# A change to a kernel

A Trainium2 kernel in Tile. Each change is traced through the code before it is run; then its result is given, and at the end why.

## The inputs

From the reference program:

~~~python
D_MODEL = 1024
BATCH = 1
SEQ = 256
DEPTH = 2
N_BRANCH = 4
BRANCH_W = D_MODEL // 4
POOL_WINDOWS = (2, 4, 8, 16)
POOL_GW = BRANCH_W // len(POOL_WINDOWS)
CONV_W = 3
DA_HEADS = 4
DA_HEAD_DIM = BRANCH_W // (2 * DA_HEADS)
DA_V_DIM = 2 * DA_HEAD_DIM
ROPE_THETA = 10000.0
Q_BLOCK = 128
SG_CHUNK = 128
SG_GROUPS = 4
SG_GW = BRANCH_W // SG_GROUPS
N_GROUPS = 4
EXPERTS_PER_GROUP = 4
N_EXPERTS = N_GROUPS * EXPERTS_PER_GROUP
TOP_K = 2
EXPERT_HIDDEN = 256
IN_COLS = BRANCH_W + 3 * BRANCH_W + 3 * BRANCH_W + 2 * BRANCH_W + N_BRANCH * D_MODEL
LN_EPS = 1e-5
NEG_INF = -1e30
DEEPNORM_ALPHA = (2 * DEPTH) ** 0.25
DEEPNORM_BETA = (8 * DEPTH) ** -0.25
kernel_name = 'hybrid_gated_pool_conv_diffattn_sgmlp_hmoe'
_drawn_inputs = setup_inputs
def setup_inputs(seed: int = 0) -> dict:
    key = jax.random.key(seed)
    ks = jax.random.split(key, 32)
    f32 = jnp.float32
    L = DEPTH
    def nrm(k, shape, scale):
        return jax.random.normal(k, shape, f32) * scale
    return {
        'x': nrm(ks[0], (BATCH, SEQ, D_MODEL), 1.0),
        'w_in': nrm(ks[1], (L, D_MODEL, IN_COLS), D_MODEL ** -0.5),
        'pool_w': nrm(ks[2], (L, len(POOL_WINDOWS), POOL_GW, POOL_GW), POOL_GW ** -0.5),
        'pool_scale': 1.0 + nrm(ks[3], (L, BRANCH_W), 0.02),
        'conv_w': nrm(ks[4], (L, CONV_W, BRANCH_W), CONV_W ** -0.5),
        'lam_q1': nrm(ks[5], (L, DA_HEAD_DIM), 0.1),
        'lam_k1': nrm(ks[6], (L, DA_HEAD_DIM), 0.1),
        'lam_q2': nrm(ks[7], (L, DA_HEAD_DIM), 0.1),
        'lam_k2': nrm(ks[8], (L, DA_HEAD_DIM), 0.1),
        'subln_g': 1.0 + nrm(ks[9], (L, DA_V_DIM), 0.02),
        'sg_ln_g': 1.0 + nrm(ks[10], (L, BRANCH_W), 0.02),
        'sg_ln_b': nrm(ks[11], (L, BRANCH_W), 0.02),
        'sg_w': nrm(ks[12], (L, SG_GROUPS, SG_CHUNK, SG_CHUNK), SG_CHUNK ** -0.5),
        'sg_b': 1.0 + nrm(ks[13], (L, SG_GROUPS, SG_CHUNK), 0.02),
        'w_branch': nrm(ks[14], (L, N_BRANCH, BRANCH_W, D_MODEL), BRANCH_W ** -0.5),
        'w_o': nrm(ks[15], (L, D_MODEL, D_MODEL), D_MODEL ** -0.5 * DEEPNORM_BETA),
        'ln1_g': 1.0 + nrm(ks[16], (L, D_MODEL), 0.02),
        'ln1_b': nrm(ks[17], (L, D_MODEL), 0.02),
        'w_rg': nrm(ks[18], (L, D_MODEL, N_GROUPS), D_MODEL ** -0.5),
        'b_rg': nrm(ks[19], (L, N_GROUPS), 0.01),
        'w_re': nrm(ks[20], (L, N_GROUPS, D_MODEL, EXPERTS_PER_GROUP), D_MODEL ** -0.5),
        'b_re': nrm(ks[21], (L, N_GROUPS, EXPERTS_PER_GROUP), 0.01),
        'w_gate': nrm(ks[22], (L, N_EXPERTS, D_MODEL, EXPERT_HIDDEN), D_MODEL ** -0.5),
        'w_up': nrm(ks[23], (L, N_EXPERTS, D_MODEL, EXPERT_HIDDEN), D_MODEL ** -0.5),
        'w_down': nrm(ks[24], (L, N_EXPERTS, EXPERT_HIDDEN, D_MODEL), EXPERT_HIDDEN ** -0.5 * DEEPNORM_BETA),
        'ln2_g': 1.0 + nrm(ks[25], (L, D_MODEL), 0.02),
        'ln2_b': nrm(ks[26], (L, D_MODEL), 0.02),
    }
def setup_inputs(seed=0):
    import zlib
    import numpy as np
    out = dict(_drawn_inputs(seed))
    spreads = {}
    factors = {'pool_scale': 8.0,
     'lam_q1': 3.562,
     'lam_k1': 3.184,
     'lam_q2': 3.397,
     'lam_k2': 6.155,
     'subln_g': 7.321,
     'sg_ln_g': 31.405,
     'sg_ln_b': 29.984,
     'sg_b': 21.436,
     'b_rg': 6.313,
     'b_re': 25.624}
    for name, (base, spread) in spreads.items():
        noise = np.random.default_rng([zlib.crc32(name.encode()), seed]).standard_normal(out[name].shape)
        drawn = base * np.exp(spread * noise) if base else spread * noise
        out[name] = __import__('jax').numpy.asarray(drawn.astype(out[name].dtype))
    for name, factor in factors.items():
        out[name] = (out[name] * factor).astype(out[name].dtype)
    return out
~~~

## The kernel

This version passes the check below. Parts that the changes do not touch are left out, as marked.

~~~python
import math
from contextlib import ExitStack, nullcontext
import numpy as np
import concourse.bass as bass
import concourse.tile as tile
from concourse import mybir
from concourse._compat import with_exitstack
F32 = mybir.dt.float32
F32R = mybir.dt.float32r
BF16 = mybir.dt.bfloat16
I32 = mybir.dt.int32
AF = mybir.ActivationFunctionType
OP = mybir.AluOpType
AX = mybir.AxisListType
L = 2
S = 256
D = 1024
P = 128
KD = D // P
ALPHA = (2 * L) ** 0.25
EPS = 1e-5
# ... lines 22 to 28 stand in the diff
NP = NE // 2
CYCLE = RAW + SPL
FIRST = CYCLE + 3
WARM = 10
FIRST_E = 33
C_COS, C_SIN, C_RC, C_IOTA, C_ODD, C_ID, C_REV, C_15 = 0, 256, 512, 544, 800, 802, 930, 934
C_N = 950
W_PS, W_CW, W_SB, W_R, W_WS, W_PW, W_G1, W_B1 = 0, 2, 8, 12, 172, 684, 940, 948
W_N = 956
# ... lines 38 to 44 stand in the diff
            if bi % 2 == 0:
                n.append(("b", br, {0: 1, 3: 2}[br], half))
    n += [("o", kh, half) for kh in range(2) for half in range(2)]
    n += [("g", e, kh) if kh < 2 else ("d", e) for e in range(NE) for kh in range(3)]
    return n
@with_exitstack
def trunk(ctx: ExitStack, tc: tile.TileContext, x, xT, wu, rows, brow, lnp, cst, ut, out):
    nc = tc.nc
    V, A, G, T = nc.vector, nc.scalar, nc.gpsimd, nc.tensor
# ... lines 54 to 56 left out
    raw_p = ctx.enter_context(tc.tile_pool(name="raw", bufs=RAW))
    sp_p = ctx.enter_context(tc.tile_pool(name="sp", bufs=SPL))
    mp = ctx.enter_context(tc.tile_pool(name="mp", bufs=1))
    big = ctx.enter_context(tc.tile_pool(name="big", bufs=1))
    sm = ctx.enter_context(tc.tile_pool(name="sm", bufs=2))
# ... lines 62 to 65 left out
    def nm(s):
        uid[0] += 1
        return f"{s}{uid[0]}"
    def f32(ap):
        return ap.bitcast(F32)
    def split(src, hi, lo, eng=V):
        A.copy(hi, src)
        eng.tensor_tensor(lo, src, f32(hi), op=OP.subtract)
    def psum():
        return ps_mm.tile([P, 512], F32, tag="mm", name=nm("mm"))
    def psumd():
        return ps_dn.tile([P, 512], F32, tag="dn", name=nm("dn"))
    def psum2():
        return [psumd(), psumd()]
    def psums():
        return ps_sm.tile([P, 512], F32, tag="sm", name=nm("ps"))
    class Unit:
        def __init__(self, l, i, pieces=1, raw=None):
            self.raw = raw if raw is not None else raw_p.tile([P, 2048], F32, tag="raw", name=nm("raw"))
            for q in range(pieces):
# ... lines 86 to 105 stand in the diff
            hi, lo = self.half(q)
            return [(hi[:, i * w:(i + 1) * w], lo[:, i * w:(i + 1) * w]) for i in range(k)]
    def begin():
# ... lines 109 to 122 stand in the diff
    pw_ = psumd()
# ... lines 124 to 133 stand in the diff
    G.memset(oneb, 1.0)
    onef = cp.tile([P, P], F32, name="onef")
    G.memset(onef, 1.0)
    cos = cs[:, C_COS:C_COS + 256]
    sin = cs[:, C_SIN:C_SIN + 256]
    rc = cs[:, C_RC:C_RC + 32].rearrange("p (j t) -> p j t", j=2)
    iota = cs[:, C_IOTA:C_IOTA + 256]
    ident = cs[:, C_ID:C_ID + 128]
# ... lines 142 to 145 left out
    G.tensor_copy(identb, ident)
    maskb = utb[:, 1, :]
    idr = cp.tile([P, P], F32R, name="idr")
    G.tensor_copy(idr, ident)
    def rstd_of(var, n, tag):
        v = sm.tile([P, n], F32, tag=tag + "v", name=nm("v"))
        V.tensor_scalar(v, var, EPS, None, op0=OP.add)
# ... lines 153 to 156 left out
        for _ in range(3):
# ... lines 158 to 167 left out
    def three(ps, pairs, first=True, last=True):
        n = len(pairs) * 3
        i = 0
        for ah, al, bh, bl in pairs:
            for a, b in ((ah, bh), (al, bh), (ah, bl)):
                T.matmul(ps, a, b, start=(first and i == 0), stop=(last and i == n - 1))
                i += 1
    def stats(src, tag, w):
        st = sm.tile([P, len(src), 6], F32, tag=tag + "st", name=nm("st"))
        for i, s_ in enumerate(src):
# ... lines 178 to 183 left out
    HS = [slice(0, 512), slice(512, 1024)]
    def load_norm(l, i):
        r = []
        for j in range(2):
            r.append(mp.tile([P, D], F32, tag="gate", bufs=2, name=nm("lnp")))
            nc.sync.dma_start(r[j], lnp[l, i + j].partition_broadcast(P))
        return r
    def tr4(src, t, half, ks=range(4)):
# ... lines 192 to 195 left out
    def row_to_channels(src, dst, t, half, ks=range(4)):
        A.copy(dst[:, half * 4 + ks[0]:half * 4 + ks[-1] + 1, t * P:(t + 1) * P], tr4(src, t, half, ks))
    def row_to_parts(src, hi, lo, t, half):
        d = (slice(None), slice(half * 4, half * 4 + 4), slice(t * P, (t + 1) * P))
        split(tr4(src, t, half), hi[d], lo[d])
    class Norm:
# ... lines 202 to 216 left out
        def all(self):
            for _ in range(3):
# ... lines 219 to 222 left out
        def scale(self, xs, g, src):
            return V.scalar_tensor_tensor(xs, src, self.mv[:, 0:1], g, op0=OP.subtract, op1=OP.mult)
        def shift(self, xs, b):
            return V.scalar_tensor_tensor(xs, xs, self.y[:, 0:1], b, op0=OP.mult, op1=OP.add)
    class Router:
# ... lines 228 to 231 left out
        def first(self, s_, src, w):
# ... lines 233 to 247 left out
        def choose(self):
# ... lines 249 to 254 left out
            self.m, o = yield from self.first("1", self.l5, 5)
# ... lines 256 to 262 left out
            self.m2, self.o2 = yield from self.first("2", e2, 4)
# ... lines 264 to 273 left out
        def gate(self):
# ... lines 275 to 277 left out
            A.activation(ge, self.l5[:, 0, :], AF.Exp, bias=ngm, accum_out=gsum)
            d = self.new("d", [4])
            V.tensor_tensor(d, self.m2, self.m[:, 1:], op=OP.subtract)
# ... lines 281 to 286 left out
            A.activation(ed, dm, AF.Exp)
# ... lines 288 to 302 left out
            V.tensor_tensor(self.gh[:, :, 1], self.g16, f32(self.gh[:, :, 0]), op=OP.subtract)
            yield
    def step(gen, n=1):
        for _ in range(n):
# ... lines 307 to 319 left out
    def expert_act(ps, gate, si=None):
        si = si or act_tile()
        A.activation(si, ps[:, 0:256], AF.Silu)
        V.scalar_tensor_tensor(si, ps[:, 256:512], gate, si, op0=OP.mult, op1=OP.mult)
        return si
    def parts_of(ps, yy=None):
        yy = parts_tile() if yy is None else yy
        split(ps, yy[:, 0], yy[:, 1])
        return yy
    def tail(l, x_in, mhi, mlo, rw, wg, sw, unit, last):
        tks = [slice(0, P), slice(P, 2 * P)]
# ... lines 331 to 334 left out
        xh = big.tile([P, 2, D], F32R, tag="thi", name=nm("xh"))
        xl = big.tile([P, 2, D], F32R, tag="tlo", name=nm("xl"))
        po = [[psum(), psum()] for _ in range(2)]
        wo = {}
        for kh in range(2):
            for half in range(2):
                u = unit()
                wo[kh, half] = u.views(0, 2) + u.views(1, 2)
        feed = [(e, j) for p in range(NP + 1) for e, j in
                ([(2 * p + i, j) for j in range(2) for i in range(2)] if p < NP else [])
                + ([(2 * p - 2 + i, 2) for i in range(2)] if p else [])]
        at = {f_: i for i, f_ in enumerate(feed)}
        us = []
        limit = len(feed) + (0 if last else 4)
        def look(n):
# ... lines 350 to 356 stand in the diff
                    if i in (8, 9):
                        r = two[0][:, (i - 8) * 2048:(i - 7) * 2048]
                    elif i == 10:
                        r = big.tile([P, 2048], F32, tag="acc", name=nm("w1"))
                    else:
                        r = None if (i if i < 8 else i - FIRST) % CYCLE in range(RAW) else sp_p.tile([P, 2048], F32, tag="sp", name=nm("wr"))
                    us.append(Unit(l, FIRST_E + 3 * feed[i][0] + feed[i][1], raw=r))
        two = []
        def raw(e, j):
            i = at[e, j]
            look(min(i + FIRST, FIRST + 8) if i < 11 else i + CYCLE)
            return us[i].raw
        def out_part(t, kh, half):
            three(po[t][half], [(mhi[:, 4 * kh + k, tks[t]], mlo[:, 4 * kh + k, tks[t]], *wo[kh, half][k]) for k in range(4)],
                  first=(kh == 0), last=(kh == 1))
        quarter = {}
        def out_quarter(t, half, q):
            c = slice(q * 256, (q + 1) * 256)
            quarter[q] = (po[t][half] if q == 0 else psumd())[:, :256]
            three(quarter[q], [(mhi[:, 4 * kh + k, tks[t]], mlo[:, 4 * kh + k, tks[t]], wo[kh, half][k][0][:, c], wo[kh, half][k][1][:, c])
                                      for kh in range(2) for k in range(4)])
        def res(t, half, st, qs=(0, 1)):
            c = slice(half * 512 + qs[0] * 256, half * 512 + qs[-1] * 256 + 256)
            ps = po[t][half] if len(qs) == 2 else quarter[qs[0]]
            V.scalar_tensor_tensor(x1[:, t, c], x1[:, t, c], ALPHA, ps, op0=OP.mult, op1=OP.add)
            for q in qs:
                V.bn_stats(st[:, 2 * half + q, :], x1[:, t, half * 512 + q * 256:half * 512 + (q + 1) * 256])
        def parts(t, half, n_):
            xs = x1[:, t, HS[half]]
            A.activation(xs, xs, AF.Identity, bias=n_.nmr, scale=n_.y)
            split(xs, xh[:, t, HS[half]], xl[:, t, HS[half]], G)
        def logits(lg, t, ks):
            for k in ks:
                T.matmul(lg, rT[:, k, tks[t]], wg[:, k, 0:20], start=(k == 0), stop=(k == KD - 1))
        Q = [mp.tile([P, NE, CAP], F32R, tag="qk", bufs=2, name=nm("Q")) for _ in range(2)]
# ... lines 392 to 405 left out
        def gather(c, k, t):
            if xg[c] is None:
                xg[c] = mp.tile([P, KD, 512], F32, tag="T16b" if c == 0 else "T16a", name=nm("xg"))
            if t == 0:
                pgs[k] = psumd() if c or k in (4, 6) else psums() if k == 5 else psum()
            for i, xx in enumerate((xh, xl)):
                T.matmul(pgs[k], xx[:, t, k * P:(k + 1) * P], Q[t][:, 8 * c:8 * c + 8, :].rearrange("p e s -> p (e s)"),
                         start=(t == 0 and i == 0), stop=(t == 1 and i == 1))
        def gathered(c, k):
            g_, b_ = rw[:, W_G1 + k:W_G1 + k + 1], rw[:, W_B1 + k:W_B1 + k + 1]
            if k % 2 == 0:
                A.activation(xg[c][:, k, :], pgs[k], AF.Identity, bias=b_, scale=g_)
# ... lines 418 to 420 left out
        def keep_warm(q, n, ps):
            for _ in range(n):
                T.matmul(ps, idr, q[:, 0:8, :].rearrange("p e s -> p (e s)"), start=True, stop=True)
        with manual():
# ... lines 425 to 438 left out
            parts(0, 0, n0)
            parts(0, 1, n0)
# ... lines 441 to 443 left out
            step(c0, 2)
# ... lines 445 to 466 left out
            step(c1, 2)
            n1.offset()
            parts(1, 0, n1)
            parts(1, 1, n1)
# ... lines 471 to 487 left out
            key = sm.tile([P, 16], F32, tag="key", name=nm("key"))
# ... lines 489 to 491 left out
            def slot_gates():
# ... lines 493 to 497 left out
                for j in range(2):
                    r = slice(j * CAP, (j + 1) * CAP)
                    V.tensor_reduce(gs[r, :], gp[r, :, 2 * j:2 * j + 2], axis=AX.X, op=OP.add)
            def counts():
# ... lines 502 to 504 left out
                V.scalar_tensor_tensor(key, cn, 16.0, down15, op0=OP.mult, op1=OP.add)
                V.max(top[:, 0:8], key)
# ... lines 507 to 510 left out
            def spare(i, base, q, gt):
                oh = sm.tile([P, 16], F32, tag="oh", name=nm("oh"))
                V.tensor_scalar(oh, key, top[:, i:i + 1], None, op0=OP.is_equal)
                for t in range(2):
                    sg = sm.tile([P, 2], F32, tag="osg", name=nm("osg"))
                    for j, v in enumerate((rts[t].s16, rts[t].g16)):
# ... lines 517 to 521 left out
            def fetch(i, ww, wd):
                eu = nc.values_load(ei[0:1, i:i + 1], engines=(mybir.EngineType.SP,), min_val=l * NU + FIRST_E,
                                    max_val=l * NU + FIRST_E + 45)
                for j, w in enumerate((ww[:, 0:2048], ww[:, 2048:4096], wd)):
                    nc.sync.dma_start(w, wu[bass.ds(eu + j, 1)].rearrange("a p c -> p (a c)"))
            def gu(p, kh, ps):
                w = [raw(2 * p + j, kh) for j in range(2)]
                for k in range(4):
                    for j in range(2):
                        c = (p % 4) * P + j * CAP
                        T.matmul(ps[j * CAP:(j + 1) * CAP, :], xg[p // 4][:, 4 * kh + k, c:c + CAP],
                                 w[j][:, k * 512:(k + 1) * 512], start=(kh == 0 and k == 0), stop=(kh == 1 and k == 3))
            def down(p, aT, pd, halves=(0, 1)):
                w = [raw(2 * p + j, 2) for j in range(2)]
                for half in halves:
                    for k in range(2):
                        for j in range(2):
                            c = slice(j * CAP, (j + 1) * CAP)
                            T.matmul(pd[half][c, :], aT[:, k, c], w[j][:, k * 1024 + half * 512:k * 1024 + (half + 1) * 512],
                                     start=(k == 0), stop=(k == 1))
            def scatter(p, qt, yy, halves=(0, 1), ts=(0, 1)):
                for half in halves:
                    for t in ts:
                        for i in range(2):
                            T.matmul(acc[t][half], qt[:, tks[t]], yy[half][:, i], start=(p == 0 and i == 0), stop=(p == NP - 1 and i == 1))
            def residual_parts(t):
                hl = big.tile([P, 2, D], F32R, tag="acc", name=nm("hl"))
                A.mul(hl[:, 0], x1[:, t, :], ALPHA)
                V.scalar_tensor_tensor(hl[:, 1], x1[:, t, :], ALPHA, f32(hl[:, 0]), op0=OP.mult, op1=OP.subtract)
                return hl
            def residual_mm(t, hl):
                for half in range(2):
                    for i in range(2):
                        T.matmul(acc[t][half], idr, hl[:, i, HS[half]], start=False, stop=False)
            def start(p):
                ps = psums()
                gu(p, 0, ps)
                return ps
            def turn(p, si, qt=None, aT=None, tp=None):
                tp = psums() if tp is None else tp
                for t in range(2):
                    T.transpose(tp[:, tks[t]], f32(Q[t][:, 2 * p:2 * p + 2, :].rearrange("p e s -> p (e s)")), ident)
# ... lines 564 to 566 left out
                A.copy(aT, tp[:, S:].rearrange("p (j q) -> p j q", j=2))
                qt = qt or slots_tile()
                A.copy(qt, tp[:, :S])
                return qt, aT
            def end(p, ps, si=None):
                gu(p, 1, ps)
                return expert_act(ps, gs[:, p:p + 1], si)
# ... lines 574 to 577 left out
            ps = start(0)
            gu(0, 1, ps)
            slot_gates()
            si = expert_act(ps, gs[:, 0:1])
# ... lines 582 to 588 left out
            todo = None
            more = {1: (0, 1, 2, 3), 2: (4, 5, 6, 7)}
            def pair(p, si, todo, ps=None):
                ps = ps or start(p + 1)
                qt, aT = turn(p, si)
                if todo:
                    scatter(*todo)
                si = end(p + 1, ps)
# ... lines 597 to 601 left out
            si, todo = pair(0, si, None)
            acc = [[psum(), psum()] for _ in range(2)]
            for p in range(1, 4):
                si, todo = pair(p, si, todo)
# ... lines 606 to 608 left out
            oo = big.tile([P, 1040], F32, tag="tlo", name=nm("oo"))
# ... lines 610 to 613 left out
            wd = big.tile([P, 2048], F32, tag="thi", name=nm("od"))
        with tc.If(most > 16 * CAP + 15):
            fetch(0, ww, wd)
        with manual():
            hl = residual_parts(0)
            si, todo = pair(4, si, todo)
            residual_mm(0, hl)
            hl = residual_parts(1)
            si, todo = pair(5, si, todo)
            residual_mm(1, hl)
            gb2 = big.tile([P, 2, D], F32, tag="acc", name=nm("lnp"))
            nc.sync.dma_start(gb2, lnp[l, 2:4].partition_broadcast(P))
# ... lines 626 to 631 stand in the diff
        def turn6():
            return turn(6, si, qt=qt)[1]
        def end6():
            end(7, ps, si7)
        def out6(aT, half):
            pd = {half: psumd()}
            down(6, aT, pd, (half,))
            parts_of(pd[half], yy[half])
# ... lines 640 to 656 stand in the diff
            y = mp.tile([P, 2, D], F32, tag="T16a", name=nm("y"))
# ... lines 658 to 668 stand in the diff
            def done(t, half):
                if last:
                    nc.sync.dma_start(out[t * P:(t + 1) * P, HS[half]], y[:, t, HS[half]])
                else:
                    row_to_parts(y, nhi, nlo, t, half)
            def scale(n_, t, half):
                n_.scale(y[:, t, HS[half]], gb2[:, 0, HS[half]], acc[t][half])
            def shift(n_, t, half):
# ... lines 677 to 687 left out
            if last:
                sq = sm.tile([P, 6], F32, tag="sq", name=nm("sq"))
                mv = sq[:, 4:6]
                for half in range(2):
                    A.activation(y[:, 1, HS[half]], acc[1][half], AF.Identity, accum_out=sq[:, half:half + 1])
# ... lines 693 to 696 left out
                for half in range(2):
                    A.activation(y[:, 1, HS[half]], acc[1][half], AF.Square, bias=nmu, accum_out=sq[:, 2 + half:3 + half])
                scale(n0, 0, 0)
                for half in range(2):
                    ys = y[:, 1, HS[half]]
                    A.activation(ys, acc[1][half], AF.Identity, bias=nmu)
                    G.tensor_tensor(ys, ys, gb2[:, 0, HS[half]], op=OP.mult)
# ... lines 704 to 707 left out
                A.mul(ys, ys, n0.y)
# ... lines 709 to 712 left out
                done(0, 1)
                G.tensor_tensor(ys, ys, gb2[:, 1, HS[0]], op=OP.add)
                n1.newton()
                n1.newton()
                shift(n1, 1, 0)
                done(1, 0)
                shift(n1, 1, 1)
                done(0, 0)
                done(1, 1)
# ... lines 722 to 731 stand in the diff
        return None if last else (x2d, nhi, nlo, us[len(feed):])
    def overflow(topi, counts, spare, fetch, ww, wd, oo, q, gt, x1, acc, pair):
        tks = [slice(0, P), slice(P, 2 * P)]
        rows4 = [slice(j * MORE, (j + 1) * MORE) for j in range(4)]
        xs = oo[:, 0:256].rearrange("p (k s) -> p k s", k=KD)
        xt = oo[:, 256:512]
        su = oo[:, 512:576]
        si = oo[:, 576:704]
        aT = oo[:, 704:768].rearrange("p (k s) -> p k s", k=2)
        yq = sp_p.tile([P, 1280], F32R, tag="sp", name=nm("yq"))
        yo = yq[:, 0:1024].rearrange("p (i b c) -> p i b c", i=2, b=2)
        qt = yq[:, 1024:1280]
        def chunk(i, base, pair=None):
# ... lines 745 to 750 left out
            A.copy(xt, pg)
            if pair:
                at = pair[0]()
            tp = psumd()[:, :S]
            for t in range(2):
                T.transpose(tp[:, tks[t]], q[t], ident)
            V.tensor_copy(qt, tp)
            tp = psumd()[:, :S]
            for h in range(2):
                T.transpose(tp[:, tks[h]], xt[:, tks[h]], ident)
            A.copy(xs.rearrange("p (j h) s -> p h j s", h=2), tp.rearrange("p (h j s) -> p h j s", h=2, j=4))
            gp = psumd()[:, :1]
            for t in range(2):
                T.matmul(gp, q[t], gt[:, t:t + 1], start=(t == 0), stop=(t == 1))
            g_ = sm.tile([P, 1], F32, tag="og", name=nm("og"))
# ... lines 766 to 772 stand in the diff
            for k in range(KD):
                for j in range(4):
                    T.matmul(ps[rows4[j]], xs[:, k, :], wv[:, k, j], start=(k == 0), stop=(k == KD - 1))
            A.activation(su, ps[:, 0, :], AF.Silu)
            V.scalar_tensor_tensor(si.rearrange("p (b c) -> p b c", b=2), ps[:, 1:2, :].to_broadcast([P, 2, 64]), g_[:, 0:1],
# ... lines 778 to 783 stand in the diff
                r = slice(b * 64, b * 64 + 64)
                A.copy(aT[r], tp[r].rearrange("p (k b s) -> p b k s", k=2, b=2)[:, b])
            if pair:
                pair[3]()
            pd = psumd()[:, :256]
            for k in range(2):
                for j in range(4):
                    T.matmul(pd[rows4[j], :], aT[:, k, :], wd[:, k * 1024 + j * 256:k * 1024 + (j + 1) * 256],
                             start=(k == 0), stop=(k == 1))
            for b in range(2):
                A.mul(yo[:, 0, b], pd, odd[:, b:b + 1])
                V.scalar_tensor_tensor(yo[:, 1, b], pd, odd[:, b:b + 1], f32(yo[:, 0, b]), op0=OP.mult, op1=OP.subtract)
            if pair:
                pair[4]()
            for t in range(2):
                for half in range(2):
                    r = slice(half * 64, half * 64 + 64)
                    for i_ in range(2):
                        T.matmul(acc[t][half], qt[r, tks[t]], yo[r, i_].rearrange("p b c -> p (b c)"), start=False, stop=False)
# ... lines 803 to 816 left out
                    experts(i + 1)
        with tc.If(counts[0] > 16 * CAP + 15) as c:
            with manual():
                chunk(0, CAP, pair)
            with tc.If(counts[1] > 16 * CAP + 15):
                past(counts[0], 0, CAP + MORE)
                experts(1)
        with c.Else(), manual():
# ... lines 825 to 831 stand in the diff
        nxt_u = [0]
        def unit():
            i = nxt_u[0]
            nxt_u[0] += 1
            if i < len(early):
                return early[i]
            return Unit(l, i)
        lam_init = 0.8 - 0.6 * math.exp(-0.3 * l)
        tks = [slice(0, P), slice(P, 2 * P)]
        merged = big.tile([P, 2, D], F32, tag="acc", name=nm("acc"))
        mhi = mlo = None
# ... lines 843 to 873 stand in the diff
        V.tensor_tensor(wg[:, :, 20:40], wr, rw[:, W_B1:W_B1 + 8, None].to_broadcast([P, KD, 20]), op=OP.mult)
        wsum = sm.tile([P, 40], F32, tag="wsum", name=nm("wsum"))
        V.tensor_reduce(wsum, wg.rearrange("p k c -> p c k"), axis=AX.X, op=OP.add)
        pw = psums()[:, :40]
        T.matmul(pw, onef, wsum, start=True, stop=True)
        sw = sm.tile([P, 40], F32, tag="sw", name=nm("sw"))
        V.tensor_copy(sw[:, 0:20], pw[:, 0:20])
        V.tensor_tensor(sw[:, 20:40], pw[:, 20:40], bc[:, B_R:B_R + 20], op=OP.add)
        def proj_ch():
            u = unit()
            res = [psum()[:, :S] for _ in range(2)]
            for q in range(2):
                for j in range(2):
                    c = slice(j * P, (j + 1) * P)
                    three(res[j], [(w[0][:, c], w[1][:, c], thi[:, 4 * q + k, :], tlo[:, 4 * q + k, :])
                                   for k, w in enumerate(u.views(q, 4))], first=(q == 0), last=(q == 1))
# ... lines 890 to 901 left out
        for name in ("q", "k"):
# ... lines 903 to 910 left out
            rot.append(src)
        qr, kr = rot
        A.mul(gsub, bc[:, B_SUB:B_SUB + 256], 1.0 - lam_init)
        def get_lam(after):
# ... lines 915 to 921 left out
            with tc.issue_after(after.ins):
                A.activation(le, ls, AF.Exp)
            lam = sm.tile([P, 1], F32, tag="lm", name=nm("lm"))
            V.tensor_tensor(lam, le[:, 0:1], le[:, 1:2], op=OP.subtract)
# ... lines 926 to 928 left out
        for t in range(2):
            nk = (t + 1) * P
            po = psums()[:, :256]
            for hp in range(2):
                ss = [b.rearrange("p (h k) -> p h k", h=2)[:, :, :nk] for b in psum2()]
                for h in range(2):
                    for m in range(2):
                        r0 = (hp * 2 + m) * 32
                        T.matmul(ss[m][:, h, :], qr[r0:r0 + 32, h, tks[t]], kr[r0:r0 + 32, h, :nk],
# ... lines 938 to 948 left out
                for m in range(2):
                    for h in range(2):
                        ex = A.activation(sc[:, m, h, :], ss[m][:, h, :], AF.Exp, bias=mx[:, m, h:h + 1], scale=SCALE,
# ... lines 952 to 956 left out
                for h in range(2):
                    V.tensor_scalar(sc[:, 1, h, :], sc[:, 1, h, :], den[:, 1, h:h + 1], None, op0=OP.mult)
                    V.scalar_tensor_tensor(sc[:, 0, h, :], sc[:, 0, h, :], den[:, 0, h:h + 1], sc[:, 1, h, :],
                                           op0=OP.mult, op1=OP.subtract)
                tp = psums().rearrange("p (h k) -> p h k", h=2)[:, :, :nk]
                for h in range(2):
                    for kt in range(t + 1):
                        T.transpose(tp[:, h, tks[kt]], sc[:, 0, h, tks[kt]], ident)
                aT = mp.tile([P, 2, 256], F32, tag="aT", bufs=2, name=nm("aT"))[:, :, :nk]
                A.copy(aT, tp)
                for h in range(2):
                    hd = hp + 2 * h
                    for kt in range(t + 1):
                        T.matmul(po[:, hd * 64:(hd + 1) * 64], aT[:, h, tks[kt]], vt[:, kt, hd * 64:(hd + 1) * 64],
                                 start=(kt == 0), stop=(kt == t))
            sq = mp.tile([P, 256], F32, tag="yc", bufs=2, name=nm("sq"))
            A.activation(sq, po, AF.Square, scale=0.125)
# ... lines 974 to 977 left out
            for h in range(4):
                c = slice(h * 64, (h + 1) * 64)
# ... lines 980 to 983 left out
            split(tp[:, :256].rearrange("p (j q) -> p j q", j=2), yh[2][:, :, tks[t]], yl[2][:, :, tks[t]])
# ... lines 985 to 988 left out
        G.memset(ap_[:, :, :PADW], 0.0)
        for j in range(2):
            A.copy(ap_[:, j, PADW:], res[j])
        s2 = ct()
        G.memset(s2[:, :, 0:1], 0.0)
        V.tensor_tensor(s2[:, :, 1:], ap_[:, :, 1:], ap_[:, :, :W1 - 1], op=OP.add)
        s4 = ct()
        G.memset(s4[:, :, 0:2], 0.0)
# ... lines 997 to 1002 left out
        for j, r, sums in ((0, slice(64, 128), s4), (0, slice(0, 64), s2), (1, slice(0, 64), s8), (1, slice(64, 128), s16)):
            V.tensor_tensor(dd[r, j, :16], sums[r, j, PADW:PADW + 16], rc[r, j, :], op=OP.mult)
            V.tensor_scalar(dd[r, j, 16:], sums[r, j, PADW + 16:], rc[r, j, 15:16], None, op0=OP.mult)
        V.tensor_tensor(dd, dd, ap_[:, :, PADW:], op=OP.subtract)
# ... lines 1007 to 1010 left out
        for j in range(2):
            A.mul(dq[:, j, :], pp[:, j, :], rw[:, W_PS + j:W_PS + j + 1])
        split(dq, yh[0], yl[0])
# ... lines 1014 to 1016 left out
        for j in range(2):
            A.copy(gbt[:, j, :], res[j])
        res = proj_ch()
        for j in range(2):
            A.copy(gct[:, j, :], res[j])
        res = proj_ch()
        z = ct()
        G.memset(z[:, :, 0:2], 0.0)
        for j in range(2):
            V.tensor_tensor(z[:, j, 2:2 + S], res[j], gct[:, j, :], op=OP.mult)
        for j in range(2):
            w = [rw[:, W_CW + 3 * j + i:W_CW + 3 * j + i + 1] for i in range(3)]
            A.mul(gct[:, j, :], z[:, j, 0:S], w[0])
            for i in (1, 2):
                V.scalar_tensor_tensor(gct[:, j, :], z[:, j, i:i + S], w[i], gct[:, j, :], op0=OP.mult, op1=OP.add)
        V.tensor_tensor(gct, gct, gbt, op=OP.mult)
        split(gct, yh[1], yl[1])
        wsm = rw[:, W_WS:W_WS + 512].rearrange("p (g t) -> p g t", g=4)
        G.affine_select(wsm, wsm, pattern=[[0, 4], [1, P]], base=0, channel_multiplier=-1,
                        compare_op=OP.is_ge, fill=0.0)
        for t in range(2):
            vv = uv[:, t, 256:]
            mv, rs = stats([vv], "sgl", 256)
            vn = mp.tile([P, 256], F32, tag="yc", bufs=2, name=nm("vn"))
            V.scalar_tensor_tensor(vn, vv, mv[:, 0:1], bc[:, B_SG:B_SG + 256], op0=OP.subtract, op1=OP.mult)
# ... lines 1042 to 1044 left out
            for g in range(4):
                c = slice(g * 64, (g + 1) * 64)
                T.matmul(pg[:, c], wsm[:, g, :], vn[:, c], start=True, stop=True)
            for g in range(4):
                c = slice(g * 64, (g + 1) * 64)
                V.scalar_tensor_tensor(yd[:, c], pg[:, c], rw[:, W_SB + g:W_SB + g + 1], uv[:, t, c],
# ... lines 1051 to 1054 left out
            split(tp[:, :256].rearrange("p (j q) -> p j q", j=2), yh[3][:, :, tks[t]], yl[3][:, :, tks[t]])
        for half in range(2):
            wb = None
            for bi, br in enumerate((0, 1, 3, 2)):
                g_ = mp.tile([P, 2, 512], F32, tag="gate", bufs=2, name=nm("gate"))
                pg = [psum(), psum()]
                for kh in range(2):
                    u = unit()
                    for q in range(2):
                        k0 = kh * 4 + q * 2
                        for t in range(2):
                            three(pg[t], [(thi[:, k0 + k, tks[t]], tlo[:, k0 + k, tks[t]], *w) for k, w in enumerate(u.views(q, 2))],
                                  first=(k0 == 0), last=(k0 == 6))
                for t in range(2):
                    A.activation(g_[:, t, :], pg[t], AF.Sigmoid)
                if bi % 2 == 0:
                    wb = unit()
                pb = psum2()
                for t in range(2):
                    three(pb[t], [(yh[br][:, k, tks[t]], yl[br][:, k, tks[t]], *w) for k, w in enumerate(wb.views(bi % 2, 2))])
# ... lines 1075 to 1082 left out
            for t in range(2):
# ... lines 1084 to 1086 left out
                d = (slice(None), slice(half * 4, half * 4 + 4), tks[t])
                split(tp.rearrange("p (k c) -> p k c", k=4), mhi[d], mlo[d])
        return tail(l, x_in, mhi, mlo, rw, wg, sw, unit, last)
    xt, (thi, tlo) = x, first
    for l in range(L):
        r = layer(l, xt, thi, tlo, l == L - 1, early)
        if r is not None:
            xt, thi, tlo, early = r
def constants():
    c = np.zeros((P, C_N), np.float32)
    half = 16
# ... lines 1098 to 1112 left out
        c[:, C_ODD + b] = np.arange(P) // MORE % 2 == b
    c[:, C_ID:C_ID + 128] = np.eye(P)
    c[:, C_REV:C_REV + 4] = [4, 3, 2, 1]
    c[:, C_15:C_15 + 16] = 15 - np.arange(16)
    u = np.zeros((P, 2, P), np.float32)
    u[:, 0] = i[:, None] < i[None, :]
    u[:, 1] = np.where(i[:, None] >= i[None, :], 0.0, -1e30)
# ... lines 1120 to 1126 stand in the diff
    I = {k: np.asarray(v) for k, v in inputs.items()}
    f = np.float32
    def kt(w):
        k = w.shape[0] // P
        return w.reshape(k, P, w.shape[1]).transpose(1, 0, 2).reshape(P, 2048)
# ... lines 1132 to 1138 stand in the diff
                w = I["w_in"][l][n[3] * 512:(n[3] + 1) * 512, c0:c0 + 512]
            elif n[0] == "b":
                units[l * NU + i] = np.concatenate(
                    [I["w_branch"][l, b][:, n[3] * 512:(n[3] + 1) * 512].reshape(2, P, 512).transpose(1, 0, 2).reshape(P, 1024)
                     for b in n[1:3]], axis=1)
                continue
            elif n[0] == "o":
                w = I["w_o"][l][n[1] * 512:(n[1] + 1) * 512, n[2] * 512:(n[2] + 1) * 512]
            elif n[0] == "g":
                r = slice(n[2] * 512, (n[2] + 1) * 512)
                w = np.concatenate([I["w_gate"][l, n[1]][r], I["w_up"][l, n[1]][r]], axis=1)
            else:
                w = I["w_down"][l, n[1]]
# ... lines 1152 to 1155 left out
    for l in range(L):
        rows[l, :, W_PS:W_PS + 2] = I["pool_scale"][l].reshape(2, P).T
        for j in range(2):
            rows[l, :, W_CW + 3 * j:W_CW + 3 * j + 3] = I["conv_w"][l][:, j * P:(j + 1) * P].T
            for q in range(2):
                rows[l, q * 64:(q + 1) * 64, W_PW + j * P + q * 64:W_PW + j * P + (q + 1) * 64] = I["pool_w"][l, 2 * j + q]
        rows[l, :, W_SB:W_SB + 4] = I["sg_b"][l].T
        wr = np.concatenate([I["w_rg"][l], I["w_re"][l].transpose(1, 0, 2).reshape(D, 16)], axis=1)
        rows[l, :, W_R:W_R + 160] = wr.reshape(KD, P, 20).transpose(1, 0, 2).reshape(P, 160)
        rows[l, :, W_G1:W_G1 + 8] = I["ln1_g"][l].reshape(KD, P).T
        rows[l, :, W_B1:W_B1 + 8] = I["ln1_b"][l].reshape(KD, P).T
        rows[l, :, W_WS:W_WS + 512] = I["sg_w"][l].transpose(2, 0, 1).reshape(P, 512)
        brow[l, B_SUB:B_SUB + 256] = np.tile(I["subln_g"][l], 4)
        brow[l, B_SG:B_SG + 256] = I["sg_ln_g"][l]
        brow[l, B_SBB:B_SBB + 256] = I["sg_ln_b"][l]
        brow[l, B_R:B_R + 4] = I["b_rg"][l]
        brow[l, B_R + 4:B_R + 20] = I["b_re"][l].reshape(16)
        for i, n in enumerate(("lam_q1", "lam_k1", "lam_q2", "lam_k2")):
            brow[l, B_LAM + 32 * i:B_LAM + 32 * (i + 1)] = I[n][l]
        for i, n in enumerate(("ln1_g", "ln1_b", "ln2_g", "ln2_b")):
            lnp[l, i] = I[n][l]
    x = I["x"][0]
    cst, ut = constants()
    arrs = {
        "x": x.reshape(2, P, D).transpose(1, 0, 2),
# ... lines 1181 to 1187 stand in the diff
        arrays[f"in_{name}_dram"] = a
        args.append(nc.dram_tensor(f"in_{name}_dram", a.shape, mybir.dt.from_np(a.dtype), kind="ExternalInput").ap())
    args.append(nc.dram_tensor("out_0_dram", (S, D), F32, kind="ExternalOutput").ap())
    with tile.TileContext(nc, schedule_with_timeline_sim=True) as tc:
        trunk(tc, *args)
    r = run_bass_kernel_spmd(nc, [arrays], core_ids=[0])
    return r.results[0]["out_0_dram"].reshape(1, S, D)
~~~

## The check

Each version is built for the chip and then run in the instruction-level simulator with its race detector on. The run must end, and the outputs must be finite and agree with the reference within bounds. A version can fail by a data race, a semaphore race, a deadlock, NaN or inf, wrong values, a read of memory that it has not written, or a refusal by the build. The simulator fills memory that was never written with NaN and refuses most reads of bytes that still belong to an earlier tile. Tile gives a tile its slot at its first write; tiles of one tag take their slots in the order in which the code first writes them, while other ready work may be reordered; a deadlock over slots is found when the kernel is built.

## Change 1, to the kernel above

~~~diff
--- before.py
+++ after.py
@@ -22,7 +22,7 @@
 NU = 81
 SCALE = 32 ** -0.5
 RAW = 4
-SPL = 8
+SPL = 10
 CAP = 64
 MORE = 32
 NE = 16
@@ -38,7 +38,7 @@
 B_SUB, B_SG, B_SBB, B_R, B_LAM = 0, 256, 512, 768, 788
 B_N = 916
 def unit_names():
-    n = [("p", c) for c in ("u", "vv", "v", "q", "k", "pool", "gb", "gc", "h")]
+    n = [("uv", 0), ("uv", 1)] + [("p", c) for c in ("v", "q", "k", "pool", "gb", "gc", "h")]
     for half in range(2):
         for bi, br in enumerate((0, 1, 3, 2)):
             n += [("t", br, half, 0), ("t", br, half, 1)]
@@ -86,20 +86,25 @@
                 c = slice(q * 2048 // pieces, (q + 1) * 2048 // pieces)
                 self.load = nc.sync.dma_start(self.raw[:, c], wu[l * NU + i][:, c])
             self.parts = {}
-            self.pool = (0, 1) if l > 0 and i < 3 else (1,) if 3 <= i < 9 else ()
         def quarter(self, q):
             if q % 2 == 0:
-                hl = sp_p.tile([P, 2, 1024], F32R, tag="sp", name=nm("sp"))
-                self.parts[q // 2] = (hl[:, 0], hl[:, 1])
+                self.room(q // 2)
             c = slice(q % 2 * 512, q % 2 * 512 + 512)
             split(self.raw[:, q * 512:(q + 1) * 512], *(h[:, c] for h in self.parts[q // 2]))
-        def half(self, q, eng=None):
+        def room(self, q):
+            hl = sp_p.tile([P, 2, 1024], F32R, tag="sp", name=nm("sp"))
+            self.parts[q] = (hl[:, 0], hl[:, 1])
+        def high(self, q):
             if q not in self.parts:
-                eng = eng or (G if q in self.pool else V)
-                hl = sp_p.tile([P, 2, 1024], F32R, tag="sp", name=nm("sp"))
-                hi, lo = hl[:, 0], hl[:, 1]
-                split(self.raw[:, q * 1024:(q + 1) * 1024], hi, lo, eng)
-                self.parts[q] = (hi, lo)
+                self.room(q)
+            A.copy(self.parts[q][0], self.raw[:, q * 1024:(q + 1) * 1024])
+        def low(self, q):
+            hi, lo = self.parts[q]
+            V.tensor_tensor(lo, self.raw[:, q * 1024:(q + 1) * 1024], f32(hi), op=OP.subtract)
+        def half(self, q):
+            if q not in self.parts:
+                self.high(q)
+                self.low(q)
             return self.parts[q]
         def views(self, q, k):
             w = 1024 // k
@@ -109,14 +114,17 @@
         xr = raw_p.tile([P, 2048], F32, tag="raw", name=nm("xr"))
         thi = big.tile([P, KD, S], F32R, tag="thi", name=nm("thi"))
         tlo = big.tile([P, KD, S], F32R, tag="tlo", name=nm("tlo"))
-        u = Unit(0, 0, 0)
+        u = [Unit(0, i, 0) for i in range(2)]
         for q in range(4):
             c = slice(q * 512, (q + 1) * 512)
             k = slice(q * 2, q * 2 + 2)
             nc.sync.dma_start(xr[:, c], xT[:, c])
-            nc.sync.dma_start(u.raw[:, c], wu[0][:, c])
             split(xr[:, c].rearrange("p (k t) -> p k t", t=S), thi[:, k, :], tlo[:, k, :])
-            u.quarter(q)
+            for j in range(2):
+                w = 2 * q + j
+                c = slice(w % 4 * 512, w % 4 * 512 + 512)
+                nc.sync.dma_start(u[w // 4].raw[:, c], wu[w // 4][:, c])
+                u[w // 4].quarter(w % 4)
         return u, thi, tlo
     warm = mp.tile([P, 512], BF16, tag="T16b", name="warm")
     G.memset(warm, 0.0)
@@ -124,10 +132,10 @@
     for _ in range(WARM):
         T.matmul(pw_, warm[:, :P], warm, start=True, stop=True)
     u_, *first = begin()
-    early = [u_, Unit(0, 1, 2), Unit(0, 2), Unit(0, 3)]
+    early = [*u_, Unit(0, 2)]
     cs = cp.tile([P, C_N], F32, name="cs")
     utb = cp.tile([P, 2, P], BF16, name="utb")
-    with tc.issue_after(early[3].load.ins):
+    with tc.issue_after(early[2].load.ins):
         nc.sync.dma_start(cs, cst)
         nc.sync.dma_start(utb, ut)
     oneb = cp.tile([P, P], BF16, name="oneb")
@@ -350,7 +358,8 @@
             while len(us) < min(n, limit):
                 i = len(us)
                 if i >= len(feed):
-                    us.append(Unit(l + 1, i - len(feed)))
+                    us.append(Unit(l + 1, i - len(feed), raw=None if i == len(feed) else
+                                   sp_p.tile([P, 2048], F32, tag="sp", name=nm("wr"))))
                 else:
                     if i == 8:
                         two.append(mp.tile([P, 4096], F32, tag="T16a", name=nm("w2")))
@@ -626,6 +635,9 @@
             ps = start(7)
             scatter(*todo)
         look(limit)
+        for i, q in ((0, 0), (0, 1), (1, 0)) if not last else ():
+            us[len(feed) + i].room(q)
+            G.memset(f32(us[len(feed) + i].parts[q][0][:, 0:8]), 0.0)
         qt, si7, yy = slots_tile(), act_tile(), [parts_tile() for _ in range(2)]
         qt7, aT7 = slots_tile(), acts_tile()
         todo = 6, qt, yy
@@ -640,17 +652,25 @@
         def turn7():
             scatter(*todo, (1,), (0,))
             turn(7, si7, qt7, aT7, psumd())
+        def ahead(step):
+            for what, i, q in () if last else (
+                    (("high", 0, 0), ("low", 0, 0)), (("high", 0, 1), ("low", 0, 1)), (("high", 1, 0), ("low", 1, 0)),
+                    (("high", 1, 1), ("low", 1, 1), ("high", 2, 0)), (("low", 2, 0), ("high", 2, 1)), (("low", 2, 1),))[step]:
+                getattr(us[len(feed) + i], what)(q)
         overflow(topi, (most, rest), spare, fetch, ww, wd, oo, fq, fg, x1, acc,
-                 (turn6, end6, out6, lambda: scatter(*todo, (0,)), turn7))
+                 (turn6, end6, out6, lambda: scatter(*todo, (0,)), turn7, ahead))
         with manual():
             if last:
                 A.activation(gs[:, 0:1], gs[:, 0:1], AF.Square)
             pd = [psumd(), psumd()]
+            ahead(3)
             down(7, aT7, pd)
             yl_ = big.tile([P, 2, 2, 512], F32R, tag="xtok", name=nm("yl"))
             yy = []
             for half in range(2):
                 yy.append(parts_of(pd[half], yl_[:, half]))
+                if half == 0:
+                    ahead(4)
             scatter(*todo, (1,), (1,))
             for t in range(2):
                 scatter(7, qt7, yy, (0, 1), (t,))
@@ -658,11 +678,6 @@
             if not last:
                 nhi = big.tile([P, KD, S], F32R, tag="thi", name=nm("nhi"))
                 nlo = big.tile([P, KD, S], F32R, tag="tlo", name=nm("nlo"))
-            def split_next(n):
-                for i in n if not last else ():
-                    for q in range(2):
-                        us[len(feed) + i].half(q, G)
-            split_next((0, 1))
             if not last:
                 keep_warm(Q[0], 18, psumd())
             st = [sm.tile([P, 2, 6], F32, tag=f"lnst{t}", name=nm("st")) for t in range(2)]
@@ -722,10 +737,11 @@
             else:
                 norm2(0)
                 for half in range(2):
+                    done(0, half)
+                for half in range(2):
                     V.bn_stats(st[1][:, half, :], acc[1][half])
-                    done(0, half)
-                split_next((2, 3))
                 norm2(1)
+                ahead(5)
                 for half in range(2):
                     done(1, half)
                 nc.sync.dma_start(x2d, y)
@@ -766,7 +782,9 @@
             V.tensor_copy(g_, gp)
             if pair:
                 pair[1]()
+                pair[5](0)
                 pair[2](at, 0)
+                pair[5](1)
             bank = psumd()
             ps = bank[:, :P].rearrange("p (g c) -> p g c", g=2)
             wv = ww.rearrange("p (k g j c) -> p k j g c", k=KD, g=2, j=4)
@@ -778,6 +796,7 @@
                                    su[:, None, :].to_broadcast([P, 2, 64]), op0=OP.mult, op1=OP.mult)
             if pair:
                 pair[2](at, 1)
+                pair[5](2)
             tp = bank[:, P:2 * P]
             T.transpose(tp, si, ident)
             for b in range(2):
@@ -825,7 +844,9 @@
             at = pair[0]()
             pair[1]()
             for half in range(2):
+                pair[5](half)
                 pair[2](at, half)
+            pair[5](2)
             pair[3]()
             pair[4]()
     def layer(l, x_in, thi, tlo, last, early):
@@ -843,31 +864,33 @@
         us = [unit() for _ in range(2)]
         rw = big.tile([P, W_N], F32, tag="rw", name=nm("rw"))
         bc = big.tile([P, B_N], F32, tag="bc", name=nm("bc"))
-        with tc.issue_after(early[3].load.ins) if l == 0 else nullcontext():
+        with tc.issue_after(early[2].load.ins) if l == 0 else nullcontext():
             nc.sync.dma_start(rw, rows[l])
             nc.sync.dma_start(bc, brow[l].partition_broadcast(P))
         misc = big.tile([P, 2048], F32, tag="xtok", name=nm("misc"))
         uv = misc[:, 0:1024].rearrange("p (t c) -> p t c", t=2)
         vt = misc[:, 1024:1536].rearrange("p (t c) -> p t c", t=2)
         gsub = misc[:, 1536:1792]
+        us.append(unit())
         ps = {}
-        for i, q, t in [(i, q, t) for i in range(2) for q in range(4) for t in range(2)] if l == 0 else \
-                [(i, q, t) for t in range(2) for i in range(2) for q in range(4)]:
-            if q == 0:
-                ps[i, t] = psum()[:, :256]
-            w = us[i].views(q // 2, 4)[q % 2 * 2:q % 2 * 2 + 2]
-            three(ps[i, t], [(thi[:, 2 * q + k, tks[t]], tlo[:, 2 * q + k, tks[t]], *w[k]) for k in range(2)],
-                  first=(q == 0), last=(q == 3))
-            if q == 3:
-                A.activation(uv[:, t, i * 256:(i + 1) * 256], ps[i, t], AF.Gelu_apprx_tanh)
-        u = unit()
-        pv = [psum()[:, :256] for _ in range(2)]
-        for q in range(2):
-            for t in range(2):
-                three(pv[t], [(thi[:, 4 * q + k, tks[t]], tlo[:, 4 * q + k, tks[t]], *w) for k, w in enumerate(u.views(q, 4))],
+        order = [(i, q, t) for i in range(2) for q in range(4) for t in range(2)] + [(2, q, t) for q in range(2) for t in range(2)]
+        if l > 0:
+            order.sort(key=lambda x: x[2])
+        for i, q, t in order:
+            if i < 2:
+                if (i, q) == (0, 0):
+                    ps[t] = psum()
+                k = 4 * i + q
+                three(ps[t], [(thi[:, k, tks[t]], tlo[:, k, tks[t]], *us[i].views(q // 2, 2)[q % 2])], first=(k == 0), last=(k == 7))
+                if k == 7:
+                    A.activation(uv[:, t, :], ps[t], AF.Gelu_apprx_tanh)
+            else:
+                if q == 0:
+                    ps[t] = psum()[:, :256]
+                three(ps[t], [(thi[:, 4 * q + k, tks[t]], tlo[:, 4 * q + k, tks[t]], *w) for k, w in enumerate(us[2].views(q, 4))],
                       first=(q == 0), last=(q == 1))
-        for t in range(2):
-            A.copy(vt[:, t, :], pv[t])
+                if q == 1:
+                    A.copy(vt[:, t, :], ps[t])
         wr = rw[:, W_R:W_R + 160].rearrange("p (k c) -> p k c", k=KD)
         wg = big.tile([P, KD, 40], F32, tag="wg", name=nm("wg"))
         V.tensor_tensor(wg[:, :, 0:20], wr, rw[:, W_G1:W_G1 + 8, None].to_broadcast([P, KD, 20]), op=OP.mult)
@@ -1120,7 +1143,7 @@
     import ml_dtypes
     u = u.astype(ml_dtypes.bfloat16)
     return c, u
-COLS = {"pool": 0, "gb": 256, "gc": 512, "h": 768, "q": 1024, "k": 1280, "v": 1536, "u": 1792, "vv": 2048}
+COLS = {"pool": 0, "gb": 256, "gc": 512, "h": 768, "q": 1024, "k": 1280, "v": 1536, "u": 1792}
 def kernel(**inputs):
     import concourse.bacc as bacc
     from concourse.bass_utils import run_bass_kernel_spmd
@@ -1132,7 +1155,9 @@
     units = np.empty((L * NU, P, 2048), f)
     for l in range(L):
         for i, n in enumerate(unit_names()):
-            if n[0] == "p":
+            if n[0] == "uv":
+                w = I["w_in"][l][n[1] * 512:(n[1] + 1) * 512, COLS["u"]:COLS["u"] + 512]
+            elif n[0] == "p":
                 w = I["w_in"][l][:, COLS[n[1]]:COLS[n[1]] + 256]
             elif n[0] == "t":
                 c0 = 2304 + n[1] * D + n[2] * 512
@@ -1181,7 +1206,7 @@
         "xT": x.T.reshape(KD, P, S).transpose(1, 0, 2).reshape(P, 2048),
         "wu": units, "rows": rows, "brow": brow, "lnp": lnp, "cst": cst, "ut": ut,
     }
-    nc = bacc.Bacc("TRN2", target_bir_lowering=False, num_devices=1)
+    nc = bacc.Bacc("TRN2", target_bir_lowering=False, num_devices=1, dynamic_dma_scratch_size=1024)
     arrays, args = {}, []
     for name, a in arrs.items():
         a = np.ascontiguousarray(a)
~~~

### Trace

**Step 1. Hunks in order.**
- H1: `SPL` 8 to 10: slots of tag "sp"; `CYCLE` 14, `FIRST` 17.
- H2: units 0, 1 become ("uv", 0/1), K-halves of 512 columns.
- H3: `Unit` gains `room`, `high` (ScalarE), `low` (VectorE); the GpSimd split goes.
- H4: `begin` loads two units by quarters.
- H5: `early` has three units; `issue_after` on `early[2]`.
- H6: next-layer units 1 to 3 load into "sp" slots.
- H7: three `room` calls plus a `G.memset` of 8 columns each.
- H8: `ahead(step)` defined; `ahead(3)`, `ahead(4)` called.
- H9: `split_next` removed.
- H10: `done(0, ·)` moved up; `ahead(5)`.
- H11 to H13: `ahead(0..2)` in both branches of the `If`.
- H14: u/vv/v projection rewritten; PSUM tag "mm".
- H15 to H17: `COLS`, host layout, `dynamic_dma_scratch_size=1024`.

**Step 2. Do the values match (H2, H14, H16)?** Unit ("uv", n) is rows n·512 to n·512+511, columns 1792 to 2303, which is u then vv. `kt` gives k = 4 chunks of 512 columns. `views(q // 2, 2)[q % 2]` has w = 512 and picks chunk q. For (i, q) = (0,0), (1,1), (1,3), k is 0, 5, 7, matching `thi[:, k]`. `first=(k == 0)`, `last=(k == 7)` bound the group, and the output of 512 fp32 is one bank. `uv[:, t, :]` keeps u in 0:256 and vv in 256:512. The unit count stays 9, so `NU` and `FIRST_E` hold. For l > 0 the stable sort on t keeps i, q ascending. `ps[t]` is replaced at (2, 0, t), after its Gelu at k = 7. At most 4 "mm" tiles are used, against 6 tiles in the old block. The arithmetic is unchanged.

**Step 3. Does `begin` run out of slots (H4, H5)?** w = 0..7 maps to unit w // 4, quarter w % 4. "raw" holds xr, u0, u1 and unit 2, which is 4 = `RAW`. "sp" gets 4 parts. `Unit(0, 2)` has one piece, so `.load` exists. `unit()` makes unit 3 when asked. This closes.

**Step 4. Does SBUF fit (H1, H17)?** An "sp" slot is 8192 B, so growth is 16384 B per partition. The Trainium skill, page "SBUF — State Buffer", gives 224 KiB active less a 16 KiB descriptor scratch. If 1024 is bytes, 15360 B come back and the net growth is 1024 B. Several tile shapes and the `cp` pool are left out, so the total cannot be formed. All printed DMAs are on `nc.sync`, so none uses the scratch ring.

**Step 5. The expert feed with CYCLE 14.** `feed` has 32 + 16 = 48 entries. For i < 8, i = 0..3 go to "raw" and 4..7 to "sp". Entries 8 to 10 are special. For i ≥ 11, (i − 17) % 14 < 4 gives "raw" at 17–20, 31–34, 45–47. The rest go to "sp": 11–16, 21–30, 35–44. Entries 4–7 plus 11–16 are 10 = `SPL`. Entry 21 reuses 4's slot and 17 reuses 0's; entry i reuses i − 14 from 25 on. The formula scales with the constant. Look-ahead only creates waiting DMAs, so no cycle arises here.

**Step 6. Slot budget before the overflow `If` (H6, H7).** Pair p adds four gate/up entries, then the down units of pair p − 1:
- 34–37: gate/up of pair 6; 38–39: down of pair 5.
- 40–43: gate/up of pair 7; 44–45: down of pair 6; 46–47: down of pair 7.

`start(7)` reads 40 and 41 (kh = 0) before the `If`. `end6` reads 42 and 43 inside it, and `out6` reads 44 inside it. `pair(5, …)` ends with `end(6)` and, by the feed order, the down of pair 5; those closing lines are left out.

"sp" tiles written before the `If` and live into it, in layer 0:
- entries 42, 43, 44: 3
- next-layer units 49, 50, 51: 3
- memset rooms (0,0), (0,1), (1,0): 3

That is 9. `yq` is the tenth, first written inside the `If` and read only there. The total is 10 = `SPL`, with no slack. The seven new tiles take the slots of 35–41, all released by work before the `If`. Whether `parts_tile`, `slots_tile` or `act_tile` use "sp" is left out. For "raw": 45, 46, 47, 48 are 4, and 48 takes 34's slot. The count fits exactly.

**Step 7. Rooms after the `If` (H8, H10).** Three more rooms follow: (1,1) and (2,0) in `ahead(3)`, (2,1) in `ahead(4)`. After the `If`, 42, 43, 44 and `yq` are free, which is 4 slots for 3 rooms. Sources: unit 48 is in "raw"; 49 and 50 were loaded before the `If`. No room waits on later work. In layer 1, six parts plus unit 51's tile are 7 live. Unit 49's tile is released after `low(1,1)` and 50's after `low(2,1)`. Unit 3 needs two rooms and finds three free. No deadlock follows.

**Step 8. Who writes each part before its first read?**
- Rooms (0,0), (0,1), (1,0) are created at trace time outside the `If`, so `high` skips `room` in both branches.
- The taken branch calls `pair[5](0)`, `(1)`, `(2)` only under `if pair`, that is in `chunk(0, CAP, pair)`. The `Else` calls 0, 1, 2 as well.
- Each of those steps is `high` then `low` over the full 1024 columns, so both paths write all bytes, overwriting the memset's 8 columns.
- (1,1): high and low in step 3. (2,0): high in 3, low in 4. (2,1): high in 4, low in 5.
- `half` returns early once q is in `parts`. All six have both writes traced before `tail` returns.
- Unit 3 has empty `parts` and is split lazily.

With `last`, every step iterates over `()`. No unwritten read appears.

**Step 9. Legality of new operands.** `G.memset` writes SBUF, which GpSimd may do. It writes an fp32 view of a tile declared `F32R` that matmuls later read as float32r. On whether the build refuses that, the Trainium skill does not say; the bytes are overwritten by `A.copy` into the `F32R` view first. `low` has two SBUF inputs that both start at partition 0, so the quadrant hang of the page "VectorE: DVE Perf Modes" does not apply.

**Step 10. Ordering under `manual()`.** `ahead(0..4)` runs inside `manual()`, whose definition is left out. If it fixes issue order per engine, the inserted ScalarE copies wait only on the DMA of 48, 49 or 50 and on a slot, and steps 6 and 7 show these do not depend on later instructions. `low` reads `hi` across engines through a tracked tile. No semaphore is written by hand.

**Step 11. H9, H10.** The removed `split_next` takes only GpSimd waits on unit loads with it. `done(0, half)` reads `y[:, 0]` after `norm2(0)` and writes `nhi`, `nlo`. `bn_stats(st[1])` reads `acc[1]` and still precedes `norm2(1)`. The two touch different tiles, so the move is harmless.

**Step 12. Weighing.** No printed line leads to a failure. Residual risks, in order: a build refusal over space or the memset view (steps 4, 9), then a slot deadlock if an unseen tile uses "sp" (step 6). The riskiest new access is layer 1's matmul read of parts written inside the conditional. It is closed by the `room` and `G.memset` loop before the `If`, together with `pair[5](0..2)` in both branches. The forecast is a pass.

Verdict before the run: it passes the check (chance of passing: 66 in 100).

### Result

The version passed the check. It also gave the right result on a Trainium2 chip.

## Why change 1 passed

A near version deadlocked:

~~~text
DeadlockException: Deadlock detected!
Tile raw491_2754 (needed by I-2755, InstDMACopy from kernel.py::87) is waiting for a slot of tag 'raw' of pool 'raw' (bufs=4); all of that tag's slots are held by raw480_2699, raw481_2701, raw486_2725, raw487_2727.
If the tiles on a line above must be live at the same time, raise bufs= for their tag or give some of them another tag.
  line 1207, in kernel: with tile.TileContext(nc, schedule_with_timeline_sim=True) as tc:
~~~

From that version to this one (the hunks that bear on the fault; 5 others are left out):

~~~diff
--- before.py
+++ after.py
@@ -354,5 +359,6 @@
                 i = len(us)
                 if i >= len(feed):
-                    us.append(Unit(l + 1, i - len(feed)))
+                    us.append(Unit(l + 1, i - len(feed), raw=None if i == len(feed) else
+                                   sp_p.tile([P, 2048], F32, tag="sp", name=nm("wr"))))
                 else:
                     if i == 8:
~~~

The tight place is tag "raw" (`RAW = 4`) at the overflow `tc.If`. With `SPL = 10`, `CYCLE` is 14 and `FIRST` is 17, so feed entries 45, 46 and 47 land in "raw". Entry 45 is read by `out6` inside the `If`, and entries 46 and 47 by `down(7, aT7, pd)` after it. One slot is left, for next-layer unit 0 (entry 48), which `ahead(0)` and `ahead(1)` read inside the `If`.

The deciding rule is Tile's, not the chip's: a tile takes its slot at its first write, and an `If` is scheduled as one unit, so whatever it reads that is loaded outside it must be loaded beforehand. `ahead(2)` reads unit 1 (entry 49) inside it. The line `raw=None if i == len(feed) else sp_p.tile(...)` sends entries 49 to 51 to "sp", which keeps "raw" at 4.

The near version had `Unit(l + 1, i - len(feed))`, all in "raw". The message shows `raw491_2754` waiting on four holders. By the order of the `look` calls, they are likely entries 45, 46, 47 and 48, with 49 waiting.

That line also stands in the original kernel. There the last feed entries in "raw" were 39 to 42, of which only 42 is read inside the `If`, and no next-layer unit was read inside it, which likely protected it.

The trace in hindsight. Step 6 decided it: "raw" holds 45 to 48, exactly 4, and "sp" holds 10 of 10.

False steps:
- Step 10, "wait only on the DMA of 48, 49 or 50 and on a slot": three copies also follow the `G.memset` whose columns they overwrite.
- Step 11, "only GpSimd waits": `split` also issues `A.copy`, so ScalarE waits went too.

Step 5 closed on "Look-ahead only creates waiting DMAs"; such a DMA, I-2755, deadlocked the near version. Step 12 ranked the slot risk low.

Steps 4, 6 and 10 rested on left-out lines, and step 9 left the memset view open. The result settles SBUF space, the fp32 memset view and unseen "sp" users.

To carry over. When a change moves reads of prefetched tiles into a `tc.If`, or alters a constant that maps tiles to pool tags, list per tag every tile that must be loaded or written before the block and is read or written inside or after it, and every tile first written inside it. Compare that count with `bufs`.
